# Router rank and position computation, and the tensor engine's order of shared-expert work around it

A Trainium2 kernel in raw Bass, reviewed for correctness before it was run.

## The reference

~~~python
import jax, jax.numpy as jnp
from jax import lax
import numpy as np
D_MODEL = 1024
BATCH = 1
SEQ = 128
DEPTH = 1
DEC_BATCH = 1
DEC_SEQ = 256
PAST_LEN = 128
GRID_W = 64
POOL_WIDTH = 512
POOL_GROUPS = 4
POOL_GROUP_DIM = POOL_WIDTH // POOL_GROUPS
POOL_WINDOWS = (2, 4, 8, 16)
MLSTM_HEADS = 4
MLSTM_HEAD_DIM = 128
MLSTM_WIDTH = MLSTM_HEADS * MLSTM_HEAD_DIM
MIX_WIDTH = POOL_WIDTH + MLSTM_WIDTH
N_DIR = 2
GATE_COLS = N_DIR * 2 * MLSTM_HEADS
IN_COLS = POOL_WIDTH + 4 * MLSTM_WIDTH + GATE_COLS
CHUNK = 64
N_EXPERTS = 64
TOP_K = 6
N_EXPERT_GROUPS = 8
TOPK_GROUPS = 4
EXPERT_DIM = 256
SHARED_DIM = 256
ROUTED_SCALE = 2.5
N_MOD = 6
EPS = 1e-6
kernel_name = "hybrid_pool_mlstm_moe_flow_step"
def rmsnorm(x, g):
    xf = x.astype(jnp.float32)
    y = xf * lax.rsqrt(jnp.mean(xf * xf, axis=-1, keepdims=True) + EPS)
    return y * g.astype(jnp.float32)
def box_mean(x, w, axis):
    n = x.shape[axis]
    xf = x.astype(jnp.float32)
    pad = [(0, 0)] * x.ndim
    pad[axis] = (1, 0)
    cs = jnp.pad(jnp.cumsum(xf, axis=axis), pad)
    idx = jnp.arange(n)
    lo = jnp.clip(idx - w // 2, 0, n)
    hi = jnp.clip(idx + w - w // 2, 0, n)
    s = jnp.take(cs, hi, axis=axis) - jnp.take(cs, lo, axis=axis)
    shape = [1] * x.ndim
    shape[axis] = n
    cnt = (hi - lo).astype(jnp.float32).reshape(shape)
    return s / cnt
def pool_mixer(u, w_pool, pool_scale, grid):
    B, T, _ = u.shape
    ug = u.astype(jnp.float32).reshape(B, T, POOL_GROUPS, POOL_GROUP_DIM)
    diffs = []
    for g, w in enumerate(POOL_WINDOWS):
        xg = ug[:, :, g, :]
        if grid:
            rows = T // GRID_W
            x2 = xg.reshape(B, rows, GRID_W, POOL_GROUP_DIM)
            mean = box_mean(box_mean(x2, w, 1), w, 2).reshape(B, T, POOL_GROUP_DIM)
        else:
            mean = box_mean(xg, w, 1)
        diffs.append(mean - xg)
    d = jnp.stack(diffs, axis=2)
    y = jnp.einsum("btgc,gce->btge", d, w_pool).reshape(B, T, POOL_WIDTH)
    return y * pool_scale
def mlstm_scan(q, k, v, log_i, log_f, C0, n0, m0):
    B, H, T, Dh = q.shape
    nc = T // CHUNK
    def chunks(a):
        return jnp.moveaxis(a.reshape(a.shape[:2] + (nc, CHUNK) + a.shape[3:]), 2, 0)
    causal = jnp.tril(jnp.ones((CHUNK, CHUNK), dtype=bool))
    def step(carry, xs):
        C, n, m = carry
        qc, kc, vc, ai, lf = xs
        b = jnp.cumsum(lf, axis=-1)
        d_intra = jnp.where(causal, b[..., :, None] - b[..., None, :] + ai[..., None, :], -jnp.inf)
        m_inter = b + m[..., None]
        m_t = jnp.maximum(m_inter, jnp.max(d_intra, axis=-1))
        w_inter = jnp.exp(m_inter - m_t)
        p = jnp.exp(d_intra - m_t[..., None]) * jnp.einsum("bhtd,bhsd->bhts", qc, kc)
        num = w_inter[..., None] * jnp.einsum("bhtd,bhde->bhte", qc, C) + jnp.einsum("bhts,bhse->bhte", p, vc)
        den = w_inter * jnp.einsum("bhtd,bhd->bht", qc, n) + jnp.sum(p, axis=-1)
        h = num / jnp.maximum(jnp.abs(den), jnp.exp(-m_t))[..., None]
        b_last = b[..., -1]
        g = b_last[..., None] - b + ai
        m_new = jnp.maximum(b_last + m, jnp.max(g, axis=-1))
        w_c = jnp.exp(b_last + m - m_new)
        kw = jnp.exp(g - m_new[..., None])[..., None] * kc
        C_new = w_c[..., None, None] * C + jnp.einsum("bhsd,bhse->bhde", kw, vc)
        n_new = w_c[..., None] * n + jnp.sum(kw, axis=2)
        return (C_new, n_new, m_new), h
    carry0 = (C0.astype(jnp.float32), n0.astype(jnp.float32), m0.astype(jnp.float32))
    (C, n, m), h = lax.scan(step, carry0, (chunks(q), chunks(k), chunks(v), chunks(log_i), chunks(log_f)))
    h = jnp.moveaxis(h, 0, 2).reshape(B, H, T, Dh)
    return h, C, n, m
def mlstm_mixer(q, k, v, o, gate_pre, b_gate, C0, n0, m0):
    B, T, _ = q.shape
    def heads(a):
        return a.astype(jnp.float32).reshape(B, T, MLSTM_HEADS, MLSTM_HEAD_DIM).transpose(0, 2, 1, 3)
    qh = heads(q)
    kh = heads(k) * (MLSTM_HEAD_DIM ** -0.5)
    vh = heads(v)
    pre = gate_pre.astype(jnp.float32).reshape(B, T, N_DIR, 2, MLSTM_HEADS) + b_gate.astype(jnp.float32)
    pre = pre.transpose(0, 2, 3, 4, 1)
    log_i = pre[:, :, 0]
    log_f = jax.nn.log_sigmoid(pre[:, :, 1])
    h_f, Cf, nf, mf = mlstm_scan(qh, kh, vh, log_i[:, 0], log_f[:, 0], C0[:, 0], n0[:, 0], m0[:, 0])
    rev = lambda a: jnp.flip(a, axis=2)
    h_b, Cb, nb, mb = mlstm_scan(rev(qh), rev(kh), rev(vh), rev(log_i[:, 1]), rev(log_f[:, 1]),
                                 C0[:, 1], n0[:, 1], m0[:, 1])
    h = (h_f + rev(h_b)).transpose(0, 2, 1, 3).reshape(B, T, MLSTM_WIDTH)
    y = jax.nn.sigmoid(o.astype(jnp.float32)) * h
    return y, jnp.stack([Cf, Cb], axis=1), jnp.stack([nf, nb], axis=1), jnp.stack([mf, mb], axis=1)
def moe(h, w_router, b_router, w_expert_gu, w_expert_down, w_shared_gu, w_shared_down):
    T = h.shape[0]
    s = jax.nn.sigmoid(jnp.einsum("td,de->te", h, w_router.astype(jnp.float32)))
    biased = s + b_router.astype(jnp.float32)
    grouped = biased.reshape(T, N_EXPERT_GROUPS, N_EXPERTS // N_EXPERT_GROUPS)
    gscore = jnp.sum(lax.top_k(grouped, 2)[0], axis=-1)
    _, gidx = lax.top_k(gscore, TOPK_GROUPS)
    gmask = jnp.sum(jax.nn.one_hot(gidx, N_EXPERT_GROUPS, dtype=jnp.float32), axis=1)
    emask = jnp.repeat(gmask, N_EXPERTS // N_EXPERT_GROUPS, axis=1)
    masked = jnp.where(emask > 0, biased, -jnp.inf)
    _, eidx = lax.top_k(masked, TOP_K)
    sel = jnp.take_along_axis(s, eidx, axis=-1)
    wts = sel / jnp.sum(sel, axis=-1, keepdims=True) * ROUTED_SCALE
    combine = jnp.sum(jax.nn.one_hot(eidx, N_EXPERTS, dtype=jnp.float32) * wts[..., None], axis=1)
    gu = jnp.einsum("td,edf->tef", h, w_expert_gu)
    act = jax.nn.silu(gu[..., :EXPERT_DIM]) * gu[..., EXPERT_DIM:] * combine[..., None]
    routed = jnp.einsum("tef,efd->td", act, w_expert_down)
    gs = h @ w_shared_gu
    shared = (jax.nn.silu(gs[..., :SHARED_DIM]) * gs[..., SHARED_DIM:]) @ w_shared_down
    return routed + shared
def layer(x, mod, grid, C0, n0, m0, g_pre_mix, w_in, b_gate, w_pool, pool_scale, w_out, g_post_mix,
          g_pre_ffn, w_router, b_router, w_expert_gu, w_expert_down, w_shared_gu, w_shared_down, g_post_ffn):
    B, T, D = x.shape
    shift_a, scale_a, gate_a, shift_f, scale_f, gate_f = [mod[:, i][:, None, :] for i in range(N_MOD)]
    h = rmsnorm(x, g_pre_mix) * (1.0 + scale_a) + shift_a
    z = h @ w_in
    u = z[..., :POOL_WIDTH]
    o0 = POOL_WIDTH
    q = z[..., o0:o0 + MLSTM_WIDTH]
    k = z[..., o0 + MLSTM_WIDTH:o0 + 2 * MLSTM_WIDTH]
    v = z[..., o0 + 2 * MLSTM_WIDTH:o0 + 3 * MLSTM_WIDTH]
    o = z[..., o0 + 3 * MLSTM_WIDTH:o0 + 4 * MLSTM_WIDTH]
    gate_pre = z[..., o0 + 4 * MLSTM_WIDTH:]
    y_pool = pool_mixer(u, w_pool, pool_scale, grid)
    y_ml, C, n, m = mlstm_mixer(q, k, v, o, gate_pre, b_gate, C0, n0, m0)
    mix = jnp.concatenate([y_pool, y_ml], axis=-1) @ w_out
    x = x + gate_a * rmsnorm(mix, g_post_mix)
    h = rmsnorm(x, g_pre_ffn) * (1.0 + scale_f) + shift_f
    f = moe(h.reshape(B * T, D), w_router, b_router, w_expert_gu, w_expert_down,
            w_shared_gu, w_shared_down).reshape(B, T, D)
    x = x + gate_f * rmsnorm(f, g_post_ffn)
    return x, C, n, m
def setup_inputs(seed: int = 0) -> dict:
    key = jax.random.key(seed)
    ks = jax.random.split(key, 26)
    D = D_MODEL
    H, Dh = MLSTM_HEADS, MLSTM_HEAD_DIM
    def nrm(k, shape, s):
        return jax.random.normal(k, shape, jnp.float32) * s
    def gain(k):
        return 1.0 + nrm(k, (DEPTH, D), 0.05)
    b_i = nrm(ks[0], (DEPTH, N_DIR, 1, H), 0.1)
    b_f = 3.0 + 3.0 * jax.random.uniform(ks[1], (DEPTH, N_DIR, 1, H), jnp.float32)
    return {
        "x_prompt": nrm(ks[2], (BATCH, SEQ, D), 1.0),
        "x_sample": nrm(ks[3], (DEC_BATCH, DEC_SEQ, D), 1.0),
        "state_C": nrm(ks[4], (DEC_BATCH, DEPTH, N_DIR, H, Dh, Dh), 0.3),
        "state_n": nrm(ks[5], (DEC_BATCH, DEPTH, N_DIR, H, Dh), 0.3),
        "state_m": nrm(ks[6], (DEC_BATCH, DEPTH, N_DIR, H), 1.0),
        "c": nrm(ks[7], (DEC_BATCH, D), 1.0),
        "c_ctx": nrm(ks[8], (D,), 1.0),
        "w_ada": nrm(ks[9], (DEPTH, D, N_MOD * D), 0.5 * D ** -0.5),
        "b_ada": nrm(ks[10], (DEPTH, N_MOD * D), 0.1),
        "g_pre_mix": gain(ks[11]),
        "w_in": nrm(ks[12], (DEPTH, D, IN_COLS), D ** -0.5),
        "b_gate": jnp.concatenate([b_i, b_f], axis=2),
        "w_pool": nrm(ks[13], (DEPTH, POOL_GROUPS, POOL_GROUP_DIM, POOL_GROUP_DIM), POOL_GROUP_DIM ** -0.5),
        "pool_scale": 1.0 + nrm(ks[14], (DEPTH, POOL_WIDTH), 0.1),
        "w_out": nrm(ks[15], (DEPTH, MIX_WIDTH, D), MIX_WIDTH ** -0.5),
        "g_post_mix": gain(ks[16]),
        "g_pre_ffn": gain(ks[17]),
        "w_router": nrm(ks[18], (DEPTH, D, N_EXPERTS), D ** -0.5),
        "b_router": nrm(ks[19], (DEPTH, N_EXPERTS), 0.01),
        "w_expert_gu": nrm(ks[20], (DEPTH, N_EXPERTS, D, 2 * EXPERT_DIM), D ** -0.5),
        "w_expert_down": nrm(ks[21], (DEPTH, N_EXPERTS, EXPERT_DIM, D), EXPERT_DIM ** -0.5),
        "w_shared_gu": nrm(ks[22], (DEPTH, D, 2 * SHARED_DIM), D ** -0.5),
        "w_shared_down": nrm(ks[23], (DEPTH, SHARED_DIM, D), SHARED_DIM ** -0.5),
        "g_post_ffn": gain(ks[24]),
    }
def reference(x_prompt, x_sample, state_C, state_n, state_m, c, c_ctx, w_ada, b_ada, g_pre_mix, w_in,
              b_gate, w_pool, pool_scale, w_out, g_post_mix, g_pre_ffn, w_router, b_router, w_expert_gu,
              w_expert_down, w_shared_gu, w_shared_down, g_post_ffn):
    B_ctx = x_prompt.shape[0]
    B_lat = x_sample.shape[0]
    xp = x_prompt.astype(jnp.float32)
    xs = x_sample.astype(jnp.float32)
    zC = jnp.zeros((B_ctx, N_DIR, MLSTM_HEADS, MLSTM_HEAD_DIM, MLSTM_HEAD_DIM), jnp.float32)
    zn = jnp.zeros((B_ctx, N_DIR, MLSTM_HEADS, MLSTM_HEAD_DIM), jnp.float32)
    zm = jnp.zeros((B_ctx, N_DIR, MLSTM_HEADS), jnp.float32)
    new_C, new_n, new_m = [], [], []
    for l in range(DEPTH):
        wts = (g_pre_mix[l], w_in[l], b_gate[l], w_pool[l], pool_scale[l], w_out[l], g_post_mix[l],
               g_pre_ffn[l], w_router[l], b_router[l], w_expert_gu[l], w_expert_down[l],
               w_shared_gu[l], w_shared_down[l], g_post_ffn[l])
        mod_ctx = (jax.nn.silu(c_ctx.astype(jnp.float32)) @ w_ada[l] + b_ada[l]).reshape(1, N_MOD, D_MODEL)
        mod_lat = (jax.nn.silu(c.astype(jnp.float32)) @ w_ada[l] + b_ada[l]).reshape(B_lat, N_MOD, D_MODEL)
        xp, Cc, nc_, mc = layer(xp, mod_ctx, False, zC, zn, zm, *wts)
        new_C.append(Cc)
        new_n.append(nc_)
        new_m.append(mc)
        xs, _, _, _ = layer(xs, mod_lat, True, state_C[:, l], state_n[:, l], state_m[:, l], *wts)
    new_state_C = jnp.stack(new_C, axis=1)
    new_state_n = jnp.stack(new_n, axis=1)
    new_state_m = jnp.stack(new_m, axis=1)
    return (xp, xs, new_state_C, new_state_n, new_state_m)
_drawn_inputs = setup_inputs
def setup_inputs(seed=0):
    import zlib
    import numpy as np
    out = dict(_drawn_inputs(seed))
    spreads = {}
    factors = {'g_post_ffn': 4.048}
    for name, (base, spread) in spreads.items():
        noise = np.random.default_rng([zlib.crc32(name.encode()), seed]).standard_normal(out[name].shape)
        drawn = base * np.exp(spread * noise) if base else spread * noise
        out[name] = __import__('jax').numpy.asarray(drawn.astype(out[name].dtype))
    for name, factor in factors.items():
        out[name] = (out[name] * factor).astype(out[name].dtype)
    return out
~~~

## The kernel before

This version passed the check below.

Parts that the change does not touch are left out, as marked.

~~~python
from contextlib import ExitStack
import numpy as np
import concourse.bass as bass
from concourse import mybir
P = 128
D = 1024
NC = D // P
T_CTX, T_LAT = 128, 256
T = T_CTX + T_LAT
NT = T // P
GRID_W = 64
WINDOWS = (2, 4, 8, 16)
H = 4
DH = 128
DV = DH + 1
MW = H * DH
NE = 64
NG = 8
TOPK = 6
TOPG = 4
F = 256
CAP = 64
EPS = 1e-6
ROUTED_SCALE = 2.5
NEG = -1e30
BIG = 1e30
FAR = 4096.0
BLOCK = 32
SLOTS = 5
PSLOTS = 4
RING = 8
BATCH = 4
FIXED = 5
TRIPLES = 3
SINGLES = 23
FIRST_SINGLE = NE - SINGLES
ROUNDS = -(-(T - BLOCK) // CAP)
N_OVER = (T * TOPK) // (BLOCK + 1) + 1
N_OVER += -N_OVER % 4
N_TAB = NE + N_OVER + 2
OVER_PAIRS = N_OVER // 2
LIFT = float(1 << 20)
TURNED = 12
# ... lines 44 to 77 left out
PLAN = plan()
GROUPS = len(PLAN)
# ... lines 80 to 91 left out
USES = loads_by_group()
RANK_OF = {n: r for g, mine in zip(PLAN, USES) for (r, _, _), n in zip(g, mine)}
LOADS = [RANK_OF[n] for n in range(NE)]
# ... lines 95 to 108 left out
SLOT_OF, USE_OF, LOADS_IN, REFILLS = places()
BATCHES = [[0, 1, 2]] + [list(range(k, min(k + BATCH, GROUPS))) for k in range(3, GROUPS, BATCH)]
NB = len(BATCHES)
BATCH_OF = [(b, j) for b, groups in enumerate(BATCHES) for j in range(len(groups))]
ENDS = [groups[-1] + 1 for groups in BATCHES]
# ... lines 114 to 117 left out
ALU = mybir.AluOpType
ACT = mybir.ActivationFunctionType
AX = mybir.AxisListType
C_IDENT = 0
C_TRI = C_IDENT + P
C_ONES = C_TRI + P
C_MASK = C_ONES + P
C_IOTA = C_MASK + 2 * P
C_RANK = C_IOTA + P
C_INDEX = C_RANK + 1
C_ROUND = C_INDEX + 1
C_KEY = C_ROUND + ROUNDS
C_END = C_KEY + NE
# ... lines 131 to 168 left out
def build_layer(nc, t_in, t_out):
    with ExitStack() as ctx:
# ... lines 171 to 183 left out
        def sem(name):
            return ctx.enter_context(nc.semaphore(name))
# ... lines 186 to 206 left out
        tT_hi = [at(f"tT_hi{k}", [P, NC // 2, T], tail[2 + k], F32R) for k in range(2)]
        posm = at("posm", [P, NT, NE], cursor[0] + 4 * C_MASK)
        const = place("const", [P, C_END])
        onehotT = [at(f"onehotT{b}", [P, NT, P], cursor[0] + 1536 * b, F32R) for b in range(2)]
# ... lines 211 to 231 left out
        BC = region(24576)
        Z = region(49152)
# ... lines 234 to 266 left out
        hgT_over = at("hgT_over", [P, NC, P], BC)
        act_s = at("act_s", [P, 2, P], BC + 16384)
        actT_s = at("actT_s", [P, 2, P], BC + 17408)
        y_hi = at("y_hi", [P, D], BC + 16384, F32R)
# ... lines 271 to 301 left out
        R = BC
# ... lines 303 to 305 left out
        chosen = at("chosen", [P, NT, NE + 2], R + 2336)
        emask = at("emask", [P, NT, NE], R + 3136)
        top2 = at("top2", [P, NT * NG, 8], BC + 20480)
        gext = at("gext", [P, NT, NG + 4], BC + 21248)
# ... lines 310 to 328 left out
        psum = ctx.enter_context(nc.psum_tensor("psum", [P, 8 * 512], F32))
# ... lines 330 to 386 left out
        mod_dram = nc.dram_tensor("mod_rows", [2, 12, 512], F32).ap()
        first_half_done, gated_ready = sem("first_half_done"), sem("gated_ready")
        CLOSING = [(0, 1), (5, 6), (2, 3)]
        TOTAL_BANK = [0, 1, 4, 5, 6, 7]
        x_dram = nc.dram_tensor("x_mid", [P, NT, D], F32).ap()
# ... lines 392 to 404 left out
        COL = {"u": 0, "q": MW, "k": 2 * MW, "v": 3 * MW, "o": 4 * MW}
# ... lines 406 to 408 left out
        PRE = len(order) // PSLOTS
# ... lines 410 to 445 left out
        SPLIT = [(w, half) for w in ("q", "k", "v", "o", "u", "w0", "w1") for half in range(2)]
        PARTS = ((0, 2), (2, 4), (4, 6), (6, 8))
        ON_ACT = (3, 7)
# ... lines 449 to 462 left out
        LAST_HALF = SPLIT.index(("w1", 1))
        LAST_CUT = 6
# ... lines 465 to 473 left out
        SH_BANK = [0, 2, 4]
        STEPS = 9
        MAXIMA = ((slice(0, 32), slice(0, T), slice(0, T)),
# ... lines 477 to 509 left out
        HALF = (slice(0, NC // 2), slice(NC // 2, NC))
        HALVED_FIRST, HALVED_LAST = 2 * SLOTS, NE - len(PLAN[-1]) - len(PLAN[-2])
# ... lines 512 to 517 left out
        OVER_STEP = BATCHES[NB - 2][0]
        LAST = BATCHES[NB - 1][0]
        ADDED = [LAST - 1, LAST, LAST + 1]
        FIRST_ADDED = 6 * LAST
        FIRST_DONE = FIRST_ADDED - 1
        GATE, Y, GATE_CLOSING, Y_CLOSING = 2, 3, 7, 2
# ... lines 524 to 989 left out
        def _(v):
# ... lines 991 to 1103 left out
            SEG = ((0, T_CTX), (T_CTX, T))
# ... lines 1105 to 1245 left out
                v.wait_ge(tn_ready, i + 1)
                v.tensor_tensor(x[:, i, :], x[:, i, :], tn[:, :], ALU.add).then_inc(x1_ready, 1)
            def low_part(i):
                v.wait_ge(hi_ready, i + 1)
                v.tensor_tensor(h_lo[:, i, :, :], hp[:, :].rearrange("p (q c) -> p c q", c=NC),
                                h_hi[:, i, :, :].bitcast(F32), ALU.subtract)\
                    .then_inc(lo_ready, 1)
            last_low(v, LAST_CUT, NC, w_lo_last)
            mix_normed(0)
            residual(0)
            modulated(0)
            mix_normed(1)
            residual(1)
            low_part(0)
            ada_evac(10)
            modulated(1)
            mix_normed(2)
            residual(2)
            ada_evac(11)
            low_part(1)
            modulated(2)
            low_part(2)
            def sh_a(i):
                v.wait_ge(silu_ready, i + 1)
                if i:
                    v.wait_ge(aT_done, i)
                v.tensor_tensor(act_s[:, :, :].rearrange("s j q -> s q j"), sil_s[:, :].rearrange("s (q j) -> s q j", j=2),
                                bank(SH_BANK[i], F, 2 * F).rearrange("s (q j) -> s q j", j=2), ALU.mult)\
                    .then_inc(a_ready, 1)
            sh_a(0)
            v.wait_ge(grow2_in, 32)
            v.wait_ge(mod_ready, 12)
            v.tensor_tensor(modrow[:, 10:12, :], modrow[:, 10:12, :], grow[:, 0, :, :], ALU.mult).then_inc(grow2_ready, 1)
            v.wait_ge(prob_ready, 1)
            v.wait_ge(router_in, 32)
            own.link(v.tensor_tensor(biased[:, :, :], s_prob[:, :, :], b_router[:, :].unsqueeze(1).broadcast_to([P, NT, NE]),
                                     ALU.add))
            for i in range(NT):
                for g in range(NG):
                    own.add(v.max(top2[:, NG * i + g, :], biased[:, i, NG * g:NG * g + NG]))
            own.add(v.memset(gext[:, :, NG:NG + 4], BIG))
            own.add(v.memset(ext[:, :, NE:NE + 2], BIG))
            own.wait()
            own.link(v.tensor_tensor(gext[:, :, 0:NG], top2[:, :, 0:1].rearrange("p (i g) o -> p i (g o)", i=NT),
                                     top2[:, :, 1:2].rearrange("p (i g) o -> p i (g o)", i=NT), ALU.add))
            for i in range(NT):
                own.add(v.max(best[:, i, :], gext[:, i, 0:NG]))
            own.wait()
            own.link(v.memset(best[:, :, TOPG:8], BIG))
            for i in range(NT):
                own.add(v.match_replace(gout[:, i, :], best[:, i, :], gext[:, i, :], NEG))
            own.wait()
            gsel = gout[:, :, 0:NG]
            own.link(v.tensor_scalar(gsel, gsel, NEG, None, ALU.is_equal))
            own.link(v.tensor_scalar(gext[:, :, 0:NG], gsel, BIG, NEG, ALU.mult, ALU.add))
            for i in range(NT):
                own.add(v.tensor_tensor(ext[:, i, 0:NE].rearrange("p (g e) -> p g e", g=NG),
                                        biased[:, i, :].rearrange("p (g e) -> p g e", g=NG),
                                        gsel[:, i, :].unsqueeze(2).broadcast_to([P, NG, NE // NG]), ALU.mult))
            own.wait()
            for i in range(NT):
                own.add(v.tensor_tensor(ext[:, i, 0:NE].rearrange("p (g e) -> p g e", g=NG),
                                        ext[:, i, 0:NE].rearrange("p (g e) -> p g e", g=NG),
                                        gext[:, i, 0:NG].unsqueeze(2).broadcast_to([P, NG, NE // NG]), ALU.add))
            own.wait()
            for i in range(NT):
                own.add(v.max(best[:, i, :], ext[:, i, 0:NE]))
            own.wait()
            own.link(v.memset(best[:, :, TOPK:8], BIG))
            for i in range(NT):
                own.add(v.match_replace(chosen[:, i, :], best[:, i, :], ext[:, i, :], 3 * NEG))
            own.wait()
            v.tensor_scalar(emask[:, :, :], chosen[:, :, 0:NE], 3 * NEG, None, ALU.is_equal).then_inc(emask_ready, 1)
            v.wait_ge(emask_ready, 1)
            def f_last():
                for n in range(2):
                    if n == 0:
                        v.wait_ge(f_done, 2 * NT - 1)
                    else:
                        v.wait_ge(dn_used[PSLOTS - 1], 1)
                    v.tensor_copy(f_acc[:, NT - 1, 512 * n:512 * (n + 1)], bank(5 + n)).then_inc(f_added, 1)
            sh_a(1)
            own.link(v.tensor_tensor(comb[:, :, :], s_prob[:, :, :], emask[:, :, :], ALU.mult))
            own.link(v.tensor_reduce(wsum, comb[:, :, :], AX.X, ALU.add))
            own.link(v.reciprocal(wsum, wsum))
            for i in range(NT):
                own.add(v.tensor_scalar(comb[:, i, :], comb[:, i, :], wsum[:, i:i + 1], ROUTED_SCALE, ALU.mult, ALU.mult))
            own.wait()
            v.wait_ge(pos_done, 1)
            ranks = bank(3, 0, NT * NE).rearrange("p (i e) -> p i e", i=NT)
            own.link(v.scalar_tensor_tensor(posm[:, :, :], ranks, 1.0, emask[:, :, :], ALU.add, ALU.mult))
            own.link(v.tensor_scalar(posm[:, :, :], posm[:, :, :], -1.0, None, ALU.add))
            counts = bank(3, NT * NE, NT * NE + NE)
            own.link(v.scalar_tensor_tensor(key[:, :], counts, float(NE), const[:, C_KEY:C_END], ALU.mult, ALU.add))
            own.link(v.tensor_tensor(own_key[:, :], key[0:NE, :], ident[0:NE, 0:NE], ALU.mult))
            own.link(v.tensor_reduce(items[0:NE, 0:1], own_key[:, :], AX.X, ALU.add))
            v.tensor_scalar(beaten[:, :], key[0:NE, :], items[0:NE, 0:1], None, ALU.is_lt).then_inc(beaten_ready, 1)
            def weights_of(e, weights, column):
                return v.tensor_copy(weights[:, :, 2 + 2 * column:4 + 2 * column],
                                     comb2[:, :, bass.ds(e, 1), :].rearrange("p i o w -> p i (o w)"))
            def rows_of(e, rows, first, width, after=None):
                for i in range(NT):
                    dst = rows[:, i, first:first + width]
                    if after is None:
                        ins = v.tensor_scalar(dst, iota[:, 0:width], posm[:, i, bass.ds(e, 1)], None, ALU.is_equal)
                    else:
                        ins = v.tensor_scalar(dst, iota[:, 0:width], after, posm[:, i, bass.ds(e, 1)], ALU.add, ALU.is_equal)
                    if i < NT - 1:
                        own.add(ins)
                return ins
            def slots_of(e, weights, rows, column, first, width, after=None):
                own.add(weights_of(e, weights, column))
                return rows_of(e, rows, first, width, after)
            owners = {}
            def first_onehot(j, columns, last=False):
                for column in columns:
                    r, first, n = PLAN[j][column]
                    e = r if r < FIXED else v.value_load(table_r[0:1, r:r + 1], min_val=0, max_val=NE - 1)
                    owners[j, column] = e
                    ins = rows_of(e, onehot[0][:, :, P * j:P * j + P], BLOCK * first, BLOCK * n)
                    if last and column == columns[-1]:
                        ins.then_inc(oh_ready, 1)
                    else:
                        own.add(ins)
            def first_weights():
                for (j, column), e in owners.items():
                    ins = weights_of(e, token_w[:, 0, j, :, :], column)
                    if (j, column) == (2, 2):
                        ins.then_inc(tw_ready, 1)
                    else:
                        own.add(ins)
            def make_onehot(b, j):
                k = BATCHES[b][j]
                if j == 0 and b >= 2:
                    v.wait_ge(hgT_done, NC * (b - 1))
                    v.wait_ge(slots_done, ENDS[b - 2])
                for column, (r, first, n) in enumerate(PLAN[k]):
                    e = r if r < FIXED else v.value_load(table_r[0:1, r:r + 1], min_val=0, max_val=NE - 1)
                    ins = slots_of(e, token_w[:, b % 2, j, :, :], onehot[b % 2][:, :, P * j:P * j + P], column,
                                   BLOCK * first, BLOCK * n)
                    if (j, column) == (len(BATCHES[b]) - 1, len(PLAN[k]) - 1):
                        ins.then_inc(oh_ready, 1)
                    else:
                        own.add(ins)
            def make_onehot_over(jj, q):
                for half in range(2):
                    item = jj * 4 + (2 * q + half)
                    e = v.value_load(table_e[0:1, bass.ds(item + NE, 1)], min_val=0, max_val=NE - 1)
                    ins = slots_of(e, token_w[:, 0, 0, :, :], onehot_over, half, CAP * half, CAP, rank0[:, bass.ds(item, 1)])
                    if half == 0:
                        own.add(ins)
                ins.then_inc(oh_ready, 1)
            def tokens_of(made, j, ring, parts):
                v.wait_ge(slots_done, made)
                found = bank(7, 16 * j, 16 * j + 8)
                own.add(v.tensor_copy(idx[:, ring:ring + 1], found[:, 0:1]))
                for column, (first, end) in enumerate(parts):
                    q = slice(first, end)
                    ins = v.tensor_reduce(wsl[q, ring:ring + 1], found[q, 2 + 2 * column:4 + 2 * column], AX.X, ALU.add)
                    if column < len(parts) - 1:
                        own.add(ins)
                ins.then_inc(wsl_ready, 1)
            def onehot_T(par, ring):
                own.wait()
                v.tensor_scalar(onehotT[par][:, :, :], iota3[:, :, :], idx[:, ring:ring + 1], None, ALU.is_equal)\
                    .then_inc(ohT_ready, 1)
            def parts_of(k):
                return [(BLOCK * f, BLOCK * (f + n)) for _, f, n in PLAN[k]]
            HALVES = [(0, CAP), (CAP, P)]
            v.wait_ge(x_saved, 16)
            first_onehot(0, (0, 1))
            v.wait_ge(rank_done, 1)
            ranks_of = bank(3, 4 * NE, 5 * NE)
            own.link(v.scalar_tensor_tensor(ranked[:, :], ranks_of[0:NE, :], const[0:NE, C_INDEX:C_INDEX + 1],
                                            experts[0:NE, :], ALU.is_equal, ALU.mult))
            own.link(v.tensor_reduce(items[0:NE, 1:2], ranked[:, :], AX.X, ALU.add))
            v.tensor_scalar(diag_s[:, :], ident[0:NE, 0:NE], items[0:NE, 1:2], None, ALU.mult).then_inc(order_item_ready, 1)
            first_onehot(1, (0,))
            first_onehot(2, (0,))
            v.wait_ge(order_done, 1)
            v.tensor_copy(table_r[0:1, :], bank(3, 5 * NE, 6 * NE)[0:1, :]).then_inc(order_ready, 1)
            v.wait_ge(order_ready, 1)
            first_onehot(1, (1, 2))
            first_onehot(2, (1, 2), last=True)
            sh_a(2)
            own.wait()
            own.link(v.tensor_copy(comb2[:, :, :, 0], comb[:, :, :]))
# ... lines 1433 to 1671 left out
        def _(t):
# ... lines 1673 to 1880 left out
            mixed_T(0)
            mixed_T(1)
            wo_step(0, 0, 2)
            mixed_T(2)
            t.wait_ge(w_lo_ready, SPLIT.index(("w0", 1)) + 1)
            for i in range(NT):
                t.wait_ge(mT_ready, i + 1)
                wo_step(0, 1, i)
            t.wait_ge(w_lo_ready, SPLIT.index(("w1", 0)) + 1)
            wo_step(1, 0, 0)
            wo_step(1, 0, 1)
            t.wait_ge(w_lo_ready, LAST_HALF + 1)
            t.wait_ge(w_lo_last, 1)
            wo_step(1, 1, 0)
            wo_step(1, 0, 2)
            wo_step(1, 1, 1)
            wo_step(1, 1, 2)
            s_sh = PSLOTS - 1
            def tokens_T(i):
                t.wait_ge(hp_ready, i + 1)
                for c in range(NC):
                    ins = t.transpose(bank(2 * i, P * c, P * c + P), hp[:, c::NC], ident)
                    if c % 4 == 3:
                        ins.then_inc(h2T_done, 1)
            def sh_gu(i, between=None):
                t.wait_ge(gu_in[s_sh], 16 * PRE)
                for c in range(NC):
                    if c % 4 == 0:
                        t.wait_ge(h2T_ready, 2 * i + c // 4 + 1)
                    if c == 4 and between is not None:
                        tokens_T(between)
                    ins = t.matmul(bank(SH_BANK[i]), hT[:, c, P * i:P * i + P], w_gu[s_sh][:, c, :],
                                   start=(c == 0), stop=(c == NC - 1))
                ins.then_inc(sh_gu_done if i < NT - 1 else gu_used[s_sh], 1)
            def transposes(count, src, target=7):
                t.wait_ge(a_ready, count)
                for j in range(2):
                    ins = t.transpose(bank(target, P * j, P * j + P), src[:, j, :], ident)
                ins.then_inc(aT_done, 1)
            EVERY = [(i, part) for i in range(NT) for part in (h_hi, h_lo)]
            def gather(b, c, products=range(2 * NT)):
                width = P * len(BATCHES[b])
                if products[0] == 0 and NC * b + c >= 2:
                    t.wait_ge(hgT_ready, NC * b + c - 1)
                for n in products:
                    i, part = EVERY[n]
                    ins = t.matmul(bank(c % 2, 0, width), part[:, i, c, :], onehot[b % 2][:, i, 0:width],
                                   start=(n == 0), stop=(n == 2 * NT - 1))
                if products[-1] == 2 * NT - 1:
                    ins.then_inc(hgT_done, 1)
            def sh_down(i, ns=range(2)):
                t.wait_ge(actT_ready, i + 1)
                t.wait_ge(dn_in[s_sh], 16)
                for n in ns:
                    if i:
                        t.wait_ge(f_added, 2 * (i - 1) + n + 1)
                    for j in range(2):
                        ins = t.matmul(bank(5 + n), actT_s[:, j, :], w_dn[s_sh][:, j, 512 * n:512 * (n + 1)],
                                       start=(j == 0), stop=(j == 1))
                    ins.then_inc(f_done if (i, n) != (NT - 1, 1) else dn_used[s_sh], 1)
            t.wait_ge(mT_ready, NT)
            ada(10)
            tokens_T(0)
            ada(11)
            sh_gu(0, 1)
            sh_gu(1, 2)
            t.wait_ge(router_in, 32)
            t.wait_ge(h2T_ready, 2 * NT)
            t.wait_ge(mod_ready, 12)
            for i in range(NT):
                for c in range(NC):
                    ins = t.matmul(bank(6, NE * i, NE * (i + 1)), hT[:, c, P * i:P * i + P], w_router[:, c, :],
                                   start=(c == 0), stop=(c == NC - 1))
            ins.then_inc(logit_done, 1)
            transposes(1, act_s)
            sh_gu(2)
            t.wait_ge(emask_ready, 1)
            for i in range(NT):
                for k in range(i + 1):
                    t.matmul(bank(3, NE * i, NE * (i + 1)), tri if k == i else ones, emask[:, k, :],
                             start=(k == 0), stop=(k == i))
            for k in range(NT):
                ins = t.matmul(bank(3, NT * NE, NT * NE + NE), ones, emask[:, k, :], start=(k == 0), stop=(k == 2))
            ins.then_inc(pos_done, 1)
            t.wait_ge(prob_ready, 1)
            sh_down(0, (0,))
            t.wait_ge(beaten_ready, 1)
            t.matmul(bank(3, 4 * NE, 5 * NE), ones[0:NE, :], beaten[:, :], start=True, stop=True).then_inc(rank_done, 1)
            sh_down(0, (1,))
            t.wait_ge(order_item_ready, 1)
            t.matmul(bank(3, 5 * NE, 6 * NE), ones[0:NE, :], diag_s[:, :], start=True, stop=True).then_inc(order_done, 1)
            transposes(2, act_s)
            sh_down(1)
            t.wait_ge(hi_ready, NT)
            t.wait_ge(lo_ready, NT)
            t.wait_ge(oh_ready, 1)
            t.wait_ge(a_ready, 2)
            gather(0, 0)
            gather(0, 1)
            transposes(3, act_s)
            for c in range(2, NC):
                gather(0, c)
            def slots(rows, weights, j, owners):
                end = 2 + 2 * owners
                for i in range(NT):
                    ins = t.matmul(bank(7, 16 * j, 16 * j + end), rows[:, i, :], weights[:, i, 0:end],
                                   start=(i == 0), stop=(i == NT - 1))
                ins.then_inc(slots_done, 1)
            def batch_slots(b):
                for j, k in enumerate(BATCHES[b]):
                    slots(onehot[b % 2][:, :, P * j:P * j + P], token_w[:, b % 2, j, :, :], j, len(PLAN[k]))
            def combine(p, c, par):
                i, n = divmod(c, 2)
                t.wait_ge(f_added, p * 6 + (c + 5))
                for part in (y_hi, y_lo):
                    ins = t.matmul(bank(5 + n), onehotT[par][:, i, :], part[:, 512 * n:512 * (n + 1)],
                                   start=(part is y_hi), stop=(part is y_lo))
                ins.then_inc(f_done, 1)
            def tiles_of(group_slots, width):
                made = []
                for s, first, end in group_slots:
                    for col in range(first, end, width):
                        made.append((s, slice(col, col + width), col + width == end))
                return made
            def over_rows():
                t.wait_ge(item_ready, 1)
                t.matmul(bank(7, 256, 256 + N_OVER + 2), ones, diag_e[:, :], start=True, stop=True)
                t.matmul(bank(7, 384, 384 + N_OVER + 2), ones, diag_r[:, :], start=True, stop=True).then_inc(tab_done, 1)
            def gate_up(tiles, column, uses, in_halves, cs=range(NC), target=GATE):
                for c in cs:
                    for (s, loads), two in zip(uses, in_halves):
                        if c == 0 and two:
                            t.wait_ge(gu_first[s], 16 * firsts(s, loads))
                        elif c == two:
                            t.wait_ge(gu_in[s], loads * 16 + 16 * pre(s))
                    for s, rows, last in tiles:
                        ins = t.matmul(bank(target)[rows, :], column(c)[:, rows], w_gu[s][:, c, :],
                                       start=(c == 0), stop=(c == NC - 1), tile_position=(0, rows.start))
                        if c in (NC // 2 - 1, NC - 1) and last:
                            ins.then_inc(gu_used[s], 1)
            def down_part(n, j, tiles, given, target):
                for s, rows, last in tiles:
                    ins = t.matmul(bank(target + n)[rows, :], actT[:, j, rows], w_dn[s][:, j, 512 * n:512 * (n + 1)],
                                   start=(j == 0), stop=(j == 1), tile_position=(0, rows.start))
                    if given and last:
                        ins.then_inc(dn_used[s], 1)
                return ins
            def down(p, tiles, uses, target=Y):
                t.wait_ge(actT_ready, p + (NT + 1))
                for s, loads in uses:
                    t.wait_ge(dn_in[s], (loads + dn_base(s)) * 16)
                for n in range(2):
                    for j in range(2):
                        down_part(n, j, tiles, n == 1 and j == 1, target)
            def down_last(p, tiles, uses, target, between):
                t.wait_ge(actT_ready, p + (NT + 1))
                t.wait_ge(dn_first, 16 * len(uses))
                for n in range(2):
                    down_part(n, 0, tiles, False, target)
                between()
                for s, loads in uses:
                    t.wait_ge(dn_in[s], (loads + dn_base(s)) * 16)
                down_part(0, 1, tiles, False, target).then_inc(first_half_done, 1)
                down_part(1, 1, tiles, True, target)
            t.wait_ge(tw_ready, 1)
            t.wait_ge(ident_ready, NT)
            batch_slots(0)
            def combines(k):
                for c in range(6 if k else 0):
                    if c == 0:
                        t.wait_ge(y_ready, k)
                        t.wait_ge(ohT_ready, k)
                    yield combine(k - 1, c, (k + 1) % 2)
            def weights_of(k):
                uses = [load_wait(n) for n in USES[k]]
                tiles = tiles_of([(s, BLOCK * f, BLOCK * (f + n)) for (s, _), (_, f, n) in zip(uses, PLAN[k])],
                                 2 * BLOCK if all(n == 2 for _, _, n in PLAN[k]) else BLOCK)
                return uses, tiles
            def group_gate_up(k, cs=range(NC), target=GATE):
                b, j = BATCH_OF[k]
                uses, tiles = weights_of(k)
                if 0 in cs:
                    t.wait_ge(hgT_ready, NC * (b + 1))
                full = 3 * NC // 4 if k == GROUPS - 1 else NC // 2
                if k == GROUPS - 1 and NC // 2 in cs:
                    t.wait_ge(gu_third, 16 * len(uses))
                gate_up(tiles, lambda c: hgT[:, unit[b][c, j], :], uses,
                        [full if halved(n) else 0 for n in USES[k]], cs, target)
            def group(k):
                uses, tiles = weights_of(k)
                b, j = BATCH_OF[k]
                group_gate_up(k)
                chunks = chunks_of(k)
                outputs = combines(k)
                if chunks:
                    t.wait_ge(oh_ready, b + 2)
                if b == 0:
                    pieces = [(m, c, range(2 * NT)) for m, c in chunks]
                else:
                    pieces = [(m, c, some) for m, c in chunks for some in (range(0, NT), range(NT, 2 * NT))]
                def some_outputs(n):
                    for u in range(n):
                        next(outputs, None)
                def piece(n):
                    if n < len(pieces):
                        gather(*pieces[n])
                some_outputs(2)
                piece(0)
                if k == 0:
                    sh_down(2)
                transposes(k + (NT + 1), act)
                piece(1)
                some_outputs(2)
                piece(2)
                some_outputs(1)
                piece(3)
                some_outputs(1)
                if k < GROUPS - 1:
                    down(k, tiles, uses)
                else:
                    down_last(k, tiles, uses, Y, lambda: None)
                if k == OVER_STEP + 1:
                    over_rows()
                if found_after(k) is not None:
                    batch_slots(found_after(k))
            def total_parts(c):
                t.wait_ge(flo_ready, c + 1)
                t.matmul(bank(TOTAL_BANK[c]), ident_f[:, :], f_hi[:, c, :], start=True, stop=False)
                t.matmul(bank(TOTAL_BANK[c]), ident_f[:, :], f_lo[:, c // 2, 512 * (c % 2):512 * (c % 2 + 1)],
                         start=False, stop=False)
            def total_begun(c, added):
                t.wait_ge(f_added, FIRST_ADDED + added)
                t.matmul(bank(TOTAL_BANK[c]), ident, f_acc[:, c // 2, 512 * (c % 2):512 * (c % 2 + 1)],
                         start=True, stop=False)
            def total_part(c, par, part, last=False):
                return t.matmul(bank(TOTAL_BANK[c]), onehotT[par][:, c // 2, :],
                                part[:, 512 * (c % 2):512 * (c % 2 + 1)], start=False, stop=last)
            def total_more(c, par):
                for part in (y_hi, y_lo):
                    total_part(c, par, part)
            def outputs_ready(k):
                t.wait_ge(y_ready, k)
                t.wait_ge(ohT_ready, k)
            def added_output(p):
                t.wait_ge(actT_ready, p + 1 + (NT + 1))
                for part in (y_hi, y_lo):
                    ins = t.matmul(bank(GATE_CLOSING), onehotT[p % 2][:, NT - 1, :], part[:, 512:1024],
                                   start=(part is y_hi), stop=(part is y_lo))
                ins.then_inc(f_done, 1)
            def closing_groups():
                def gates_of(k, cs=range(NC)):
                    group_gate_up(k, cs, GATE_CLOSING)
                for k in range(LAST, GROUPS - 1):
                    before = (k - 1) % 2
                    if k > LAST:
                        t.wait_ge(f_added, FIRST_ADDED + k - LAST)
                    gates_of(k)
                    outputs_ready(k)
                    if k == LAST:
                        for c in range(5):
                            total_parts(c)
                    for c in range(3):
                        total_more(c, before)
                    transposes(k + (NT + 1), act, GATE_CLOSING)
                    for c in range(3, 5):
                        total_more(c, before)
                    added_output(k - 1)
                    uses, tiles = weights_of(k)
                    down(k, tiles, uses, Y_CLOSING)
                k = GROUPS - 1
                before = (k - 1) % 2
                t.wait_ge(f_added, FIRST_ADDED + len(ADDED))
                gates_of(k, range(0, NC // 2))
                outputs_ready(k)
                for c in (0, 1, 2):
                    total_more(c, before)
                gates_of(k, range(NC // 2, NC))
                for c in (3, 4):
                    total_more(c, before)
                transposes(k + (NT + 1), act, Y_CLOSING)
                total_begun(5, len(ADDED))
                total_more(5, before)
                uses, tiles = weights_of(k)
                down_last(k, tiles, uses, Y_CLOSING, lambda: None)
                t.wait_ge(ohT_ready, GROUPS)
                for n in range(2):
                    t.wait_ge(yhi_ready, GROUPS + n)
                    for i in range(NT):
                        total_part(2 * i + n, k % 2, y_hi)
                    t.wait_ge(y_ready, GROUPS + n)
                    for i in range(NT):
                        ins = total_part(2 * i + n, k % 2, y_lo, True)
                        ins.then_inc(total_done, 1)
            assert len(BATCHES[NB - 1]) == BATCH
            for k in range(LAST):
                group(k)
            def over(jj, q):
                p = jj * 2 + (GROUPS + q)
                uses = [(s, jj + (loads_of(s) + 1)) for s in (2 * q, 2 * q + 1)]
                tiles = tiles_of([(2 * q, 0, CAP), (2 * q + 1, CAP, P)], CAP)
                t.wait_ge(oh_ready, p + (NB + 1 - GROUPS))
# ... lines 2182 to 2245 left out
_INS = ["x_prompt", "x_sample", "state_C", "state_n", "state_m", "c", "c_ctx", "w_ada", "b_ada", "g_pre_mix", "w_in",
        "b_gate", "w_pool", "pool_scale", "w_out", "g_post_mix", "g_pre_ffn", "w_router", "b_router", "w_expert_gu",
        "w_expert_down", "w_shared_gu", "w_shared_down", "g_post_ffn"]
_OUTS = [(1, T_CTX, D), (1, T_LAT, D), (1, 1, 2, H, DH, DH), (1, 1, 2, H, DH), (1, 1, 2, H)]
def kernel(**inputs):
# ... lines 2251 to 2258 left out
    for key, a in arrays.items():
        t_in[key[3:]] = nc.dram_tensor(key, a.shape, mybir.dt.from_np(a.dtype), kind="ExternalInput").ap()
    t_out = [nc.dram_tensor(f"out_{i}", shape, F32, kind="ExternalOutput").ap() for i, shape in enumerate(_OUTS)]
# ... lines 2262 to 2265 left out
~~~

## The change

The change shortens the critical path from the expert counts to the expert order. The Vector engine now builds `key`, `own_key`, `items` and `beaten` first, so the rank matmul can be released early, and computes the per-token positions `posm` while that matmul runs. The tensor engine issues the second shared-expert transpose before it waits for `order_item_ready`. It also splits the last shared-expert down projection around the first routed group's transpose, so that evacuations overlap with matmuls.

~~~diff
--- before.py
+++ after.py
@@ -1331,16 +1331,16 @@
             for i in range(NT):
                 own.add(v.tensor_scalar(comb[:, i, :], comb[:, i, :], wsum[:, i:i + 1], ROUTED_SCALE, ALU.mult, ALU.mult))
             own.wait()
             v.wait_ge(pos_done, 1)
-            ranks = bank(3, 0, NT * NE).rearrange("p (i e) -> p i e", i=NT)
-            own.link(v.scalar_tensor_tensor(posm[:, :, :], ranks, 1.0, emask[:, :, :], ALU.add, ALU.mult))
-            own.link(v.tensor_scalar(posm[:, :, :], posm[:, :, :], -1.0, None, ALU.add))
             counts = bank(3, NT * NE, NT * NE + NE)
             own.link(v.scalar_tensor_tensor(key[:, :], counts, float(NE), const[:, C_KEY:C_END], ALU.mult, ALU.add))
             own.link(v.tensor_tensor(own_key[:, :], key[0:NE, :], ident[0:NE, 0:NE], ALU.mult))
             own.link(v.tensor_reduce(items[0:NE, 0:1], own_key[:, :], AX.X, ALU.add))
             v.tensor_scalar(beaten[:, :], key[0:NE, :], items[0:NE, 0:1], None, ALU.is_lt).then_inc(beaten_ready, 1)
+            ranks = bank(3, 0, NT * NE).rearrange("p (i e) -> p i e", i=NT)
+            own.link(v.scalar_tensor_tensor(posm[:, :, :], ranks, 1.0, emask[:, :, :], ALU.add, ALU.mult))
+            own.link(v.tensor_scalar(posm[:, :, :], posm[:, :, :], -1.0, None, ALU.add))
             def weights_of(e, weights, column):
                 return v.tensor_copy(weights[:, :, 2 + 2 * column:4 + 2 * column],
                                      comb2[:, :, bass.ds(e, 1), :].rearrange("p i o w -> p i (o w)"))
             def rows_of(e, rows, first, width, after=None):
@@ -1966,11 +1966,11 @@
             sh_down(0, (0,))
             t.wait_ge(beaten_ready, 1)
             t.matmul(bank(3, 4 * NE, 5 * NE), ones[0:NE, :], beaten[:, :], start=True, stop=True).then_inc(rank_done, 1)
             sh_down(0, (1,))
+            transposes(2, act_s)
             t.wait_ge(order_item_ready, 1)
             t.matmul(bank(3, 5 * NE, 6 * NE), ones[0:NE, :], diag_s[:, :], start=True, stop=True).then_inc(order_done, 1)
-            transposes(2, act_s)
             sh_down(1)
             t.wait_ge(hi_ready, NT)
             t.wait_ge(lo_ready, NT)
             t.wait_ge(oh_ready, 1)
@@ -2086,10 +2086,12 @@
                         gather(*pieces[n])
                 some_outputs(2)
                 piece(0)
                 if k == 0:
-                    sh_down(2)
+                    sh_down(2, (0,))
                 transposes(k + (NT + 1), act)
+                if k == 0:
+                    sh_down(2, (1,))
                 piece(1)
                 some_outputs(2)
                 piece(2)
                 some_outputs(1)
~~~

## The check

The check is the build for the chip, then a run in the instruction-level simulator with its race detector on. The run must end, and the outputs must be finite and agree with the reference within bounds. The ways it can end:

A. it passes
B. a data race: two accesses to the same memory (SBUF, PSUM or DRAM) that nothing orders, a PSUM bank conflict among them
C. a semaphore race: a wait that different increments can meet, or an increment or clear that is not ordered with a wait and can change what the wait sees
D. deadlock or hang: instructions wait on each other for ever, whether the build finds the cycle, the simulator stops, or the run times out
E. NaN or inf turns up in an output or on the way
F. wrong values: finite, but they differ from the reference by more than the check allows
G. a read of memory that was never written or still holds another tile's data, or an access out of bounds
H. the build refuses the kernel: no space, an operand or instruction that the hardware rules do not allow, or a check of the builder such as low-precision accumulation
I. the chip stops the program with an error

## The review, before the run

**PSUM bank 3, positions against ranks (least trust).**
- After `pos_done`, bank 3 holds the ranks in columns 0..191 and the counts in columns 192..255.
- `t.matmul(bank(3, 4 * NE, 5 * NE), ones[0:NE, :], beaten[:, :], ...)` then writes columns 256..319 of the same bank. Its output has 128 partitions, so it touches all four quadrants.
- The only wait directly before that matmul is `t.wait_ge(beaten_ready, 1)`.
- In the old order both `posm` instructions came before `key`, each through `own.link`. `beaten_ready` therefore implied that the Vector engine had finished reading bank 3.
- In the new order, `beaten` carries `.then_inc(beaten_ready, 1)`, and only afterwards does `v.scalar_tensor_tensor(posm[:, :, :], ranks, 1.0, emask...)` read bank 3, columns 0..191.
- Nothing makes the PE wait for this read, and nothing makes the read wait for the PE. `rank_done` is awaited only after `first_onehot(0, (0, 1))`.

The bytes are disjoint, but the bank and quadrants are the same. The Trainium skill's PSUM page says that accesses by two engines to one bank and quadrant collide even at disjoint columns, and that the guard must be per bank.

The timing is close as well. By the skill's VectorE cycle formula, the PSUM read of 192 fp32 elements takes about (120 + 192) / 0.96 ≈ 325 ns, starting right behind `beaten`. The matmul is released by the same completion, unless `sh_down(0, (0,))` still holds the PE. A check on ordering needs no coincidence in time.

**Values of ranks.** `start=True` on the rank matmul clears written-bits, not data. The counts group already does this in bank 3 before the ranks are read. Apart from the collision, `posm` would be right.

**The later order matmul in bank 3.** It waits on `order_item_ready`, which the Vector engine raises after `posm`, after `first_onehot(0, ...)` and after reading `ranks_of`. This one is ordered.

**SBUF of `posm`.** It lies over `C_MASK`, 192 of 256 columns, and reaches neither `C_KEY` nor `ident`. `first_onehot` reads it only after the second `own.link`. `emask` now stays live a little longer; its neighbour `chosen` does not overlap it (`chosen` ends at R+3128, `emask` starts at R+3136). The placement of `key` and `beaten` is not shown.

**Moved `transposes(2, act_s)`.**
- It needs `a_ready` 2, which `sh_a(1)` raises before any of the rank work, so there is no cycle.
- Bank 7 is free, because `sh_down(0)` waited for `actT_ready` 1.
- Both halves of `sh_down(0)` still precede it on the PE, so reuse of `actT_s` is as before.

**Split `sh_down(2)`.**
- The increments are the same: `f_done` reaches 5 with the first half, and the second half gives `dn_used[s_sh]` its first count.
- Banks 5 and 6 stay separate from bank 7.
- `y_hi` covers `actT_s`, but group 0's `down` still follows the second half in program order, so a writer of `y_hi` that waits for that output stays behind the read.
- One doubt remains. `f_last` on the Vector engine waits for `dn_used[PSLOTS - 1]`, whose increment now follows `transposes(4, act)`, which waits for `a_ready` 4. If `f_last()` were called before the Vector engine makes group 0's `act`, the two engines would wait on each other. The call is in lines left out. Making the group's `act` first is the natural order, and the bank 3 conflict comes earlier in the run anyway.

**Shapes, dtypes, numerics.** The moved instructions are unchanged, and no operand or access pattern is new. No wait is met by a different increment than before.

Chances: A 10%, B 78%, C 1%, D 7%, E 0.5%, F 1%, G 1%, H 1%, I 0.5%.

Forecast: B

## The result

The version failed with a data race.

~~~text
PsumBankConflict: PSUM bank conflict (core 0): PE WRITE(psum) and the earlier DVE READ(psum) both use PSUM bank 3, partitions 0-31, and nothing orders them: the earlier instruction is DVE instruction #373 and engine PE is only synchronized with DVE instructions through #372. Two engines may not access one 2048-byte PSUM bank within the same 32-partition quadrant at the same time, reads included and whether or not their bytes overlap (here partitions 0-127 on DVE and 0-127 on PE): the bank is one single-ported RAM per partition and the hardware does not arbitrate. On trn2 the NEFF runs to completion and NRT reports TRAINIUM_NC_ERROR_TYPE_PSUM_COLLISION (NRT_EXEC_COMPLETED_WITH_ERR, code 1004), a colliding read can return corrupted data and a colliding Activation or DVE write is mostly dropped; measured for every pairing of a PE write, an Activation read or write and a DVE read or write in one block, clean across quadrants and across banks. Order the two with a semaphore wait, or put them on different banks. (neuron-cc's scheduler fences such pairs, in a pass concourse does not run; Tile serializes the accesses to each PSUM bank.)
Prior Instruction I-3357 : DVE TensorScalarPtr out=[dt.float32@posm_78_set:[[192, 128], [1, 192]]] in=[dt.float32@psum_set+1536:[[4096, 128], [1, 192]], 1, dt.float32@emask_177_set:[[192, 128], [1, 192]]] op0=AluOpType.add reverse0=False op1=AluOpType.mult reverse1=False apply_transpose=False is_tensor_scalar_addr=False is_scalar_tensor_tensor=True is_tensor_tensor_scan=False negate_second_output=False  update:S[dve_own]++1
Current Instruction I-8326 :  PE Matmult wait:S[beaten_ready]>=1 out=[dt.float32@psum_set+1792:[[4096, 128], [1, 64]]] in=[dt.float32@beaten_184_set:[[64, 64], [1, 64]], dt.float32@const_79_set+256:[[840, 64], [1, 128]]] start_tensor_calc=True stop_tensor_calc=True tile_size=(64, 128) tile_position=(0, 0)  update:S[rank_done]++1
~~~

## The repair

A later version passed the same check. Against the failing version:

~~~diff
--- before.py
+++ after.py
@@ -1326,25 +1326,25 @@
                     v.tensor_copy(f_acc[:, NT - 1, 512 * n:512 * (n + 1)], bank(5 + n)).then_inc(f_added, 1)
             sh_a(1)
             own.link(v.tensor_tensor(comb[:, :, :], s_prob[:, :, :], emask[:, :, :], ALU.mult))
             own.link(v.tensor_reduce(wsum, comb[:, :, :], AX.X, ALU.add))
             own.link(v.reciprocal(wsum, wsum))
             for i in range(NT):
                 own.add(v.tensor_scalar(comb[:, i, :], comb[:, i, :], wsum[:, i:i + 1], ROUTED_SCALE, ALU.mult, ALU.mult))
             own.wait()
             v.wait_ge(pos_done, 1)
+            ranks = bank(3, 0, NT * NE).rearrange("p (i e) -> p i e", i=NT)
+            own.add(v.scalar_tensor_tensor(posm[:, :, :], ranks, 1.0, emask[:, :, :], ALU.add, ALU.mult))
             counts = bank(3, NT * NE, NT * NE + NE)
             own.link(v.scalar_tensor_tensor(key[:, :], counts, float(NE), const[:, C_KEY:C_END], ALU.mult, ALU.add))
             own.link(v.tensor_tensor(own_key[:, :], key[0:NE, :], ident[0:NE, 0:NE], ALU.mult))
             own.link(v.tensor_reduce(items[0:NE, 0:1], own_key[:, :], AX.X, ALU.add))
             v.tensor_scalar(beaten[:, :], key[0:NE, :], items[0:NE, 0:1], None, ALU.is_lt).then_inc(beaten_ready, 1)
-            ranks = bank(3, 0, NT * NE).rearrange("p (i e) -> p i e", i=NT)
-            own.link(v.scalar_tensor_tensor(posm[:, :, :], ranks, 1.0, emask[:, :, :], ALU.add, ALU.mult))
             own.link(v.tensor_scalar(posm[:, :, :], posm[:, :, :], -1.0, None, ALU.add))
             def weights_of(e, weights, column):
                 return v.tensor_copy(weights[:, :, 2 + 2 * column:4 + 2 * column],
                                      comb2[:, :, bass.ds(e, 1), :].rearrange("p i o w -> p i (o w)"))
             def rows_of(e, rows, first, width, after=None):
                 for i in range(NT):
                     dst = rows[:, i, first:first + width]
                     if after is None:
                         ins = v.tensor_scalar(dst, iota[:, 0:width], posm[:, i, bass.ds(e, 1)], None, ALU.is_equal)
~~~

## Which parts matter

Each of these was run through the same check:

- only the part of the repair at lines 1335 to 1335 (from `counts = bank(3, NT * NE, NT * NE + NE)`) of the failing version: failed with a data race, as before
- only the part of the repair at lines 1340 to 1341 (from `ranks = bank(3, 0, NT * NE).rearrange("p (i e) -> p i e", i=NT)`) of the failing version: read memory that it had not written, or went out of bounds ("RuntimeError: Attempt to read data for sbuf tensor posm_78 (id: 35) accessed memory that's potentially conflicting with /   - const_79 (line 179, ")

## Why

**The fault.** The change moved the first `posm` instruction behind the instruction that releases the tensor engine. In the failing version the Vector engine runs these two in a row:

- `v.tensor_scalar(beaten[:, :], key[0:NE, :], items[0:NE, 0:1], None, ALU.is_lt).then_inc(beaten_ready, 1)`
- `own.link(v.scalar_tensor_tensor(posm[:, :, :], ranks, 1.0, emask[:, :, :], ALU.add, ALU.mult))`

The second one reads `ranks`, which is `bank(3, 0, NT * NE)`: 192 columns of bank 3 on 128 partitions.

The tensor engine runs `t.wait_ge(beaten_ready, 1)` and then the matmul into `bank(3, 4 * NE, 5 * NE)`. That is columns 256 to 319 of the same bank, also on 128 partitions. The wait covers the Vector engine up to `beaten` and nothing behind it.

**The message, in numbers.** The DVE read has offset 1536 = 3 × 512 and 192 columns. The PE write has offset 1792 = 1536 + 4 × 64 and 64 columns. The bytes are disjoint, but the bank and quadrants are shared.

The message says that PE is synchronized "with DVE instructions through #372" and that the read is #373. This fits `beaten` as #372, since the PE instruction waits for `S[beaten_ready]>=1` and the read comes directly after `beaten`.

In the version before, both `posm` instructions preceded `key`. The increment of `beaten_ready` therefore also stood for the end of the read.

**The repair.** It is one move in two parts.

- The first part puts the definition of `ranks` and the reading instruction, now under `own.add`, in front of `counts`.
- The second part takes the reading instruction away from behind `beaten`.

The runs of parts show that both are needed:

- The first part alone leaves the late read in place, so bank 3 is still read behind `beaten_ready`. It failed with a data race, as before.
- The second part alone leaves no instruction that fills `posm`. The remaining subtraction of 1 then reads `posm`, which is placed at `cursor[0] + 4 * C_MASK`, over part of `const`. The run refused that read and named `const_79`.

This cures the fault. The Vector engine has read the ranks before it raises `beaten_ready`, so the existing wait covers the read. No semaphore and no wait on the tensor engine is added.

The subtraction `v.tensor_scalar(posm[:, :, :], posm[:, :, :], -1.0, None, ALU.add)` stays behind `beaten`. That is safe for bank 3, since it touches SBUF only. The early release of the rank matmul is thus kept, apart from the one PSUM read.

**What has nothing to do with it.** The repair leaves the other edits alone: the moved `transposes(2, act_s)`, and `sh_down(2)` split into `(0,)` and `(1,)`. The passing version contains them as they are.

**What is not settled.** The change from `own.link` to `own.add` lets `key` follow without a wait for `posm`. That the next `own.link` then waits for both is read from how `own` is used, and the passing run agrees with it. Whether keeping `own.link` in the new place would pass as well was not run. A further semaphore between the late read and the rank matmul, in place of the move, was not run either.

## On a chip

Yes, if the two overlap in time. That can happen: the read follows `beaten` directly on the Vector engine, and the completion of `beaten` releases the matmul, unless the tensor engine is still busy with `sh_down(0, (0,))`. By the Trainium skill's page "PSUM — Partial Sum Buffer", a TensorE write and a VectorE read in one bank and quadrant raise `PSUM_COLLISION` even at disjoint columns, the run ends with status 1004, and the read mostly returns wrong data. Here that can corrupt `posm`, and with it the slots given to tokens; no run on a chip is shown.

## The review in hindsight

The review was right, on the engines, the bank and the instruction pair of the message. The step that decided it was to ask what `beaten_ready` stood for before and after the move: "`beaten_ready` therefore implied that the Vector engine had finished reading bank 3", and then that this read now comes behind the increment. It also judged by bank and quadrant, and did not let the disjoint columns 0..191 and 256..319 close the question.

Its second suspicion was the split `sh_down(2)`, where `f_last` might wait on the Vector engine before group 0's `act` is made. The later version keeps that split and passed, so the doubt is closed. The review had already given it a low chance and placed it later in the run.

## What to carry to other kernels

When an instruction is moved past a semaphore increment on its own engine, list every wait on that semaphore and ask which reads and writes it used to cover without saying so. For PSUM, compare whole banks and 32-partition quadrants between engines, since disjoint columns do not make two accesses safe. To shorten a critical path, check for each instruction moved behind the release whether it touches the shared bank or any other memory that the released engine uses, and check that the releasing engine's last read of the bank before the other engine's access stands in front of the compute instruction whose increment is the release.
